# A change to a kernel

A Trainium2 kernel in raw Bass. Each change is traced through the code before it is run; then its result is given, and at the end why.

## The inputs

From the reference program:

~~~python
D_MODEL = 1024
BATCH = 1
SEQ = 256
DEPTH = 2
DEC_BATCH = 8
DEC_SEQ = 4
PAST_LEN = 2048
PAGE_SIZE = 128
N_BRANCH = 4
BRANCH_WIDTH = D_MODEL // N_BRANCH
EPS = 1e-6
GLA_HEADS = 4
GLA_HEAD_K = BRANCH_WIDTH // GLA_HEADS // 2
GLA_HEAD_V = BRANCH_WIDTH // GLA_HEADS
GLA_GATE_RANK = 16
GLA_GATE_TAU = 16.0
GLA_CHUNK = 32
MLA_HEADS = 4
MLA_NOPE_DIM = 64
MLA_ROPE_DIM = 32
MLA_V_DIM = BRANCH_WIDTH // MLA_HEADS
MLA_Q_LORA = 256
MLA_KV_LORA = 128
ROPE_THETA = 10000.0
Q_BLOCK = 128
RWKV_HEADS = 4
RWKV_HEAD = BRANCH_WIDTH // RWKV_HEADS
RWKV_DECAY_LORA = 64
RWKV_A_LORA = 64
RWKV_GATE_LORA = 128
RWKV_LN_EPS = 64e-5
MLSTM_HEADS = 4
MLSTM_HEAD_QK = BRANCH_WIDTH // MLSTM_HEADS
MLSTM_HEAD_V = BRANCH_WIDTH // MLSTM_HEADS
MLSTM_CHUNK = 64
MEM_LEN = 256
CA_HEADS = 4
CA_HEAD_DIM = D_MODEL // CA_HEADS
D_FF = 2816
CONV_W = 3
GLA_SIZES = (GLA_HEADS * GLA_HEAD_K, GLA_HEADS * GLA_HEAD_K, GLA_HEADS * GLA_HEAD_V, GLA_GATE_RANK, GLA_HEADS * GLA_HEAD_V)
~~~

The reference program's inputs, by name, type and shape:

~~~text
x_prompt: float32 [1, 256, 1024]
x_sample: float32 [8, 4, 1024]
mem_prompt: float32 [1, 256, 1024]
cache_ckv: float32 [2, 160, 128, 128]
cache_kpe: float32 [2, 160, 128, 32]
page_table: int32 [8, 16]
cache_mem_k: float32 [2, 8, 256, 4, 256]
cache_mem_v: float32 [2, 8, 256, 4, 256]
state_gla: float32 [2, 8, 4, 32, 64]
state_rwkv: float32 [2, 8, 4, 64, 64]
state_rwkv_shift: float32 [2, 8, 1024]
state_mlstm_c: float32 [2, 8, 4, 64, 64]
state_mlstm_n: float32 [2, 8, 4, 64]
state_mlstm_m: float32 [2, 8, 4]
state_conv: float32 [2, 8, 2, 2816]
norm_pre_mix: float32 [2, 1024]
norm_post_mix: float32 [2, 1024]
norm_pre_ca: float32 [2, 1024]
norm_post_ca: float32 [2, 1024]
norm_pre_ffn: float32 [2, 1024]
norm_post_ffn: float32 [2, 1024]
w_in: float32 [2, 1024, 7352]
gla_w_gate2: float32 [2, 16, 128]
gla_b_gate: float32 [2, 128]
gla_norm: float32 [2, 64]
mla_norm_q: float32 [2, 256]
mla_norm_kv: float32 [2, 128]
mla_w_uq: float32 [2, 256, 384]
mla_w_uk: float32 [2, 4, 128, 64]
mla_w_uv: float32 [2, 4, 128, 64]
rwkv_mu: float32 [2, 1024]
rwkv_w0: float32 [2, 256]
rwkv_w2: float32 [2, 64, 256]
rwkv_a0: float32 [2, 256]
rwkv_a2: float32 [2, 64, 256]
rwkv_g2: float32 [2, 128, 256]
rwkv_k_k: float32 [2, 256]
rwkv_k_a: float32 [2, 256]
rwkv_r_k: float32 [2, 4, 64]
rwkv_ln_w: float32 [2, 256]
rwkv_ln_b: float32 [2, 256]
mlstm_i_bias: float32 [2, 4]
mlstm_f_bias: float32 [2, 4]
mlstm_norm: float32 [2, 256]
w_branch: float32 [2, 4, 256, 1024]
w_out: float32 [2, 1024, 1024]
ca_norm_mem: float32 [2, 1024]
ca_w_q: float32 [2, 1024, 1024]
ca_w_k: float32 [2, 1024, 1024]
ca_w_v: float32 [2, 1024, 1024]
ca_w_o: float32 [2, 1024, 1024]
ffn_w_up: float32 [2, 1024, 5632]
ffn_conv_w: float32 [2, 3, 2816]
ffn_conv_b: float32 [2, 2816]
ffn_w_down: float32 [2, 2816, 1024]
~~~

## The kernel

This version passes the check below. Parts that the changes do not touch are left out, as marked.

~~~python
from contextlib import ExitStack
import numpy as np
import concourse.bass as bass
from concourse import mybir
F32 = mybir.dt.float32
I32 = mybir.dt.int32
ALU = mybir.AluOpType
ACT = mybir.ActivationFunctionType
AX = mybir.AxisListType
P = 128
D = 1024
KD = D // P
L = 2
TP, NB, TS = 256, 8, 4
NS = NB * TS
N = TP + NS
PAGES, PAGE = 16, 128
KV_SLOTS = 4
# ... lines 19 to 22 left out
MEM = 256
CH = 64
NCH = TP // CH
TT = [(0, 128), (128, 128), (256, NS)]
EXT = 1 + TP + NB * (1 + TS)
EXC = 2 + TP + NB * (2 + TS)
NEG = -1e30
DECAY = float(np.exp(-0.5))
SCALE_MLA = 96.0 ** -0.5
SCALE_CA = 256.0 ** -0.5
# ... lines 33 to 46 left out
    _v += _n
NMAT = _v
# ... lines 49 to 55 stand in the diff
NCON = _v
SLOT = 16
RING = 5
GEMM_BANKS = 4
def plan():
    tiles, at = [], 0
    def add(stage, index, n, reader, hold=False):
        nonlocal at
        tiles.append((stage, index, at, n, reader))
        if not hold:
            at += n
# ... lines 67 to 77 left out
    for half in range(2):
# ... lines 79 to 99 left out
STAGES = {
# ... lines 101 to 105 left out
                     "post_ffn_done"),
    "gla_tensor": ("gla_z", "gla_turned", "gla_att", "gla_ds", "gla_o", "gla_ss"),
# ... lines 108 to 114 stand in the diff
    "mlstm_scalar": ("ml_log", "ml_exp", "ml_sq", "ml_r"),
    "mlstm_vector": ("ml_abs", "ml_rows", "ml_gw", "ml_k", "ml_h", "ml_c", "ml_state", "ml_done"),
# ... lines 117 to 122 left out
def program(nc, t_in, t_out):
    with ExitStack() as ctx:
# ... lines 125 to 127 left out
        def S(name):
            name = SERIES.get(name, name)
            if name not in sems:
                sems[name] = ctx.enter_context(nc.semaphore(name))
            return sems[name]
        def at(name, n=1):
            return S(name), n + PLACE.get(name, 0)
# ... lines 135 to 139 left out
        X = sb("x_residual", [P, KD, N])
        H = sb("h_normed", [P, KD, N])
        O = sb("o_branches", [P, KD, N])
        SQ = sb("squares", [P, KD, N])
# ... lines 144 to 150 left out
        ps = ctx.enter_context(nc.psum_tensor("banks", [P, 8, 512], F32))
        def carve(word, *shape):
            n = int(np.prod(shape))
            assert word + n <= WORK, (word, n)
            a = work[:, word:word + n]
            if len(shape) == 2:
                a = a.rearrange("p (a b) -> p a b", a=shape[0])
            elif len(shape) == 3:
                a = a.rearrange("p (a b c) -> p a b c", a=shape[0], b=shape[1])
            return a, word + n
        def C(name, n=None, rows=P, r0=0):
            n = {"ident": P, "ones": P}.get(name, 1) if n is None else n
            return con[r0:r0 + rows, CON[name]:CON[name] + n]
# ... lines 164 to 167 left out
        ident = C("ident")
        eps, eps_r, one = C("eps"), C("eps_r"), C("one")
        kv, kr, w0 = [], [], 0
# ... lines 171 to 176 left out
        g_t1, w0 = carve(g0, N)
        g_t2, w0 = carve(w0, N)
        g_t3, w0 = carve(w0, N)
        g_cum, w0 = carve(w0, N)
        g_eb, w0 = carve(w0, N)
        g_enb, w0 = carve(w0, N)
        g_ebe, w0 = carve(w0, N)
        g_q, w0 = carve(w0, N)
        g_k, w0 = carve(w0, N)
        g_ke, w0 = carve(w0, N)
        g_ktok, w0 = carve(w0, 3, P)
        g_att, w0 = carve(w0, 3, 512)
        sqf = SQ[:, :, :].rearrange("p a b -> p (a b)")
        g_vb = sqf[:, 0:4 * NB * 64].rearrange("p (h n) -> p h n", h=4)
        g_st, w0 = carve(w0, NCH + 1, 64)
        g_ra, w0 = carve(w0, 2, N)
        g_s0, w0 = carve(w0, NB, 64)
        g_s1, _ = carve(g0, NB, 64)
        m_cqn, w0 = carve(g0, 2, N)
        m_qn, w0 = carve(w0, 2, N)
        m_rr, w0 = carve(w0, 2, N)
        m_ta, w0 = carve(w0, N)
        m_tb, w0 = carve(w0, N)
        m_kt, _ = carve(g0, 4, 512)
        m_ck, w0 = carve(w0, N)
        m_cktok, w0 = carve(w0, 3, P)
# ... lines 203 to 223 stand in the diff
        l_ie, w0 = carve(w0, EXT)
        l_me, w0 = carve(w0, EXT)
        l_b, w0 = carve(w0, N)
        l_nm, w0 = carve(w0, N)
        l_g, w0 = carve(w0, N)
        L_WE, L_EM, L_WI, L_SO = 0, N, 2 * N, 2 * N + NS
        l_rows, w0 = carve(w0, 2 * N + NS + NB)
        l_mo, w0 = carve(w0, 1 + NB)
        l_m0, w0 = carve(w0, NB)
        l_gw, w0 = carve(w0, 24)
        l_kw, w0 = carve(w0, 3, 256)
        l_w, w0 = carve(w0, 4, 416)
        l_vb, w0 = carve(w0, 4, NB * 64)
        l_c0, w0 = carve(w0, 2, NB * 64)
        l_n0, w0 = carve(w0, 2, NB)
        l_nbc, w0 = carve(w0, 2, NB, 64)
        l_so, w0 = carve(w0, 2, NB)
        l_qw, w0 = carve(w0, 2, NS)
        l_den, w0 = carve(w0, 2, N)
        l_h, w0 = carve(w0, 2, N)
        l_r, w0 = carve(w0, 2, N)
        l_cp, w0 = carve(w0, 2, 64)
        l_np, w0 = carve(w0, 2)
        r_tw, w0 = carve(0, N)
        r_sg, w0 = carve(w0, N)
        r_s, w0 = carve(w0, 2, N)
        r_a, w0 = carve(w0, 2, N)
        r_g, w0 = carve(w0, 2, N)
        r_kk, w0 = carve(w0, 2, N)
        r_t, w0 = carve(w0, 2, N)
        r_cs, w0 = carve(w0, 2, N)
        r_csx, w0 = carve(w0, 2, N)
        r_cse, w0 = carve(w0, 2, N)
        r_rk, w0 = carve(w0, 2, N)
        r_al, w0 = carve(w0, 2, N)
        r_be, w0 = carve(w0, 2, N)
        r_ka, w0 = carve(w0, 2, N)
        r_rh, w0 = carve(w0, 2, N)
        r_bo, w0 = carve(w0, 2, N)
        r_d = work[:, w0 - 5 * 2 * N:w0 - 5 * 2 * N + 8 * (EXT - 1)].rearrange("p (a b) -> p a b", a=8)
        r_tok, w0 = carve(w0, 4, 256)
        r_at, w0 = carve(w0, 4, P)
        r_tm, w0 = carve(w0, 4, P)
        r_tt, w0 = carve(w0, 4, P)
        r_x, w0 = carve(w0, 4, P)
        r_off, w0 = carve(w0, 4, P)
        r_bt, w0 = carve(w0, 4, P)
        r_rb, w0 = carve(w0, 4, P)
        r_rkm, w0 = carve(w0, 4, P)
        r_bv, w0 = carve(w0, 256)
        r_gt, w0 = carve(w0, 2, P)
        r_u, w0 = carve(w0, 256)
        r_st, w0 = carve(w0, 2, 64)
        r_s0, w0 = carve(w0, 2, NB * 64)
# ... lines 278 to 281 left out
        c_mem, w0 = carve(0, KD, MEM)
        c_mkt, w0 = carve(w0, KD, MEM)
        c_mv, w0 = carve(w0, 2, D)
        c_kv = []
# ... lines 286 to 299 stand in the diff
        f_s, w0 = carve(w0, KF, 2 * NB)
        f_o, w0 = carve(w0, KF, 2 * (1 + NB))
        def per_batch(ap, n):
            return ap.rearrange("p (b t) -> p b t", t=n)
        def smp(ap):
            return per_batch(ap[:, TP:N], TS)
# ... lines 306 to 326 left out
        def dma(eng, name, dst, src):
            dq[name] = dq.get(name, 0) + 16
            eng.dma_start(dst, src).then_inc(S(name), 16)
        with nc.Block() as block:
            @block.sync
            def _(sp):
                sp.dma_start(con[:, :], t_in["const"]).then_inc(S("load_once"), 16)
                sp.dma_start(X[:, :, :], t_in["x"]).then_inc(S("load_once"), 16)
                sp.dma_start(pages[:, :], t_in["pages"]).then_inc(S("load_once"), 16)
                sp.wait_ge(*at("load_once", 48))
        with nc.Fori(0, L) as layer:
# ... lines 338 to 347 left out
            with nc.Block() as block:
                @block.sync
                def _(sp):
                    def slot(s):
                        if s >= RING:
                            sp.wait_ge(*at("gemm_done", slot_done(s - RING)))
                        src = t_in["w"][bass.ds(layer, 1), s].rearrange("o p a -> (o p) a")
# ... lines 355 to 361 stand in the diff
                            full = S(f"kv_full{b % KV_SLOTS}")
                            src = t_in["pool_ckv"][bass.ds(layer, 1), bass.ds(page, 1)].rearrange("o g p a -> (o g p) a")
                            sp.dma_start(kv[b % KV_SLOTS][:, p, :], src).then_inc(full, 16)
                            src = t_in["pool_kpe"][bass.ds(layer, 1), bass.ds(page, 1)].rearrange("o g p a -> (o g p) a")
                            r = slice(32 * (p % 4), 32 * (p % 4) + 32)
                            sp.dma_start(kr[b % KV_SLOTS][r, p // 4, :], src).then_inc(full, 16)
# ... lines 368 to 379 left out
                def _(pool):
# ... lines 381 to 411 left out
                    for i in range(2 * NB):
                        if i >= 4:
                            pool.wait_ge(*at("ca_ss_s", i - 3) if i < 4 + NB else at("ca_o_s", i - 3 - NB))
                        src = t_in["mem_k" if i < NB else "mem_v"][bass.ds(layer, 1), i % NB].rearrange("o p a -> (o p) a")
                        dma(pool, f"ca_full{i % 4}", c_kv[i % 4][:, :], src)
                        if i == 3:
# ... lines 418 to 424 stand in the diff
                    dma(pool, "stores_conv", dram_out("conv_ps"), f_o[:, :, :])
                    pool.wait_ge(*at("stores_conv", 16))
                @block.tensor
                def _(pe):
                    mm = nc.tensor.matmul
                    def add(out, lhs, rhs):
                        return mm(out, lhs, rhs, start=False, stop=True, skip_group_check=True)
                    def put(out, lhs, rhs):
                        return mm(out, lhs, rhs, start=True, stop=True, skip_group_check=True)
                    def turn(out, in_):
                        k = in_.shape[0]
                        return nc.tensor.transpose(out, in_, ident[0:k, 0:k])
# ... lines 437 to 534 left out
                    put(ps[:, 3, 0:N], C("ones"), SQ[:, 4, :]).then_inc(S("mla_ss"), 1)
# ... lines 536 to 550 left out
                    for qt in range(2):
# ... lines 552 to 560 left out
                        for b in range(qt + 1):
                            for h in range(4):
                                last = turn(ps[:, 4 + b, h * P:(h + 1) * P], m_p[:, h, b * P:(b + 1) * P])
                        last.then_inc(S("mla_pt"), 1)
                        pe.wait_ge(*at("mla_ptc", qt + 1))
                        for h in range(4):
                            for b in range(qt + 1):
                                last = mm(ps[:, 6, h * P:(h + 1) * P], m_cktok[:, b, :], m_pt[:, b, h, :],
# ... lines 569 to 633 stand in the diff
                        last = put(ps[hb:hb + 64, h // 2, 0:N], M("uv", h * 64, (h + 1) * 64), m_ol[:, h, :])
# ... lines 635 to 637 left out
                    for i, (c0, n) in enumerate(TT):
# ... lines 639 to 831 left out
                    pe.wait_ge(*at("mixed", KD))
# ... lines 833 to 847 left out
                    for qt in range(2):
# ... lines 849 to 859 left out
                        for h in range(4):
                            for j in range(2):
                                d = 2 * h + j
                                for b in range(2):
                                    last = mm(ps[:, 6 + d // 4, d % 4 * P:(d % 4 + 1) * P], c_mv[:, b, d * P:(d + 1) * P],
# ... lines 865 to 896 stand in the diff
                    sum_squares("pre_ffn")
                    pe.wait_ge(*at("pre_ffn_done"))
                    for g, t in tiles_of("ffn_a", "ffn_g"):
                        gemm(g, lambda k: H[:, k, :])
# ... lines 901 to 905 left out
                def _(act):
                    step = Steps(act, "act_step")
                    A = nc.scalar.activation
                    def copy(out, in_, signal=None):
                        step(A(out, in_, ACT.Copy), signal)
                    def wait(name, n=1):
                        act.wait_ge(*at(name, n))
# ... lines 913 to 955 left out
                    for qt in range(2):
                        nk = (qt + 1) * P
                        wait("mla_max", qt + 1)
                        for h in range(4):
                            step(A(m_p[:, h, 0:nk], ps[:, h, 0:nk], ACT.Exp, bias=m_nm[:, h:h + 1], scale=SCALE_MLA,
                                   accum_out=m_sum[:, h:h + 1]), "mla_p" if h == 3 else None)
                        wait("mla_pt", qt + 1)
                        for b in range(qt + 1):
                            copy(m_pt[:, b, :, :], ps[:, 4 + b, :].rearrange("p (h t) -> p h t", h=4),
# ... lines 965 to 982 stand in the diff
                    step(A(l_t[0:4, :], l_t[0:4, :], ACT.Exp))
                    step(A(l_t[0:4, :], l_t[0:4, :], ACT.Ln, bias=one[0:4, :]), "ml_log")
                    wait("ml_rows")
                    step(A(l_rows[0:4, :], l_rows[0:4, :], ACT.Exp), "ml_exp")
# ... lines 987 to 1051 left out
                    wait("mixed", KD)
# ... lines 1053 to 1072 left out
                    for qt in range(2):
                        wait("ca_max", qt + 1)
                        for h in range(4):
                            step(A(c_p[:, h, :], ps[:, h, 0:MEM], ACT.Exp, bias=c_nm[:, h:h + 1], scale=SCALE_CA,
                                   accum_out=c_sum[:, h:h + 1]), "ca_p" if h == 3 else None)
                        wait("ca_pt", qt + 1)
                        copy(c_pt, ps[:, 4:6, :].rearrange("p b (h t) -> p b h t", h=4), "ca_ptc")
# ... lines 1080 to 1090 stand in the diff
                    wait("post_ca_done")
                    squares("pre_ffn", X[:, :, :])
# ... lines 1093 to 1111 left out
                def _(dve):
                    step = Steps(dve, "dve_step")
                    v = nc.vector
                    def wait(name, n=1):
                        dve.wait_ge(*at(name, n))
                    def tt(out, a, b, op, signal=None):
                        step(v.tensor_tensor(out, a, b, op), signal)
                    def ts(out, a, s1, s2, op0, op1=None, signal=None):
                        if op1 is None:
                            step(v.tensor_scalar(out, a, s1, None, op0), signal)
                        else:
                            step(v.tensor_scalar(out, a, s1, s2, op0, op1), signal)
                    def stt(out, a, s, b, op0, op1, signal=None):
                        step(v.scalar_tensor_tensor(out, a, s, b, op0, op1), signal)
                    def copy(out, in_, signal=None):
                        step(v.tensor_copy(out, in_), signal)
                    def fill(out, value, signal=None):
                        step(v.memset(out, value), signal)
                    MUL, ADD, SUB, MAX, MIN = ALU.mult, ALU.add, ALU.subtract, ALU.max, ALU.min
# ... lines 1131 to 1188 left out
                    for r in (32, 64, 96):
                        copy(m_kp[r:r + 32, :], m_kp[0:32, :], "mla_norm" if r == 96 else None)
                    wait("mla_q")
                    copy(m_qn, ps[:, 2:4, 0:N])
                    tt(m_ta, ps[:, 4, 0:N], C("cos", N), MUL)
                    tt(m_tb, ps[:, 5, 0:N], C("sin", N), MUL)
# ... lines 1195 to 1209 stand in the diff
                        step(v.tensor_reduce(m_mx[:, :], ps[:, 0:4, 0:nk], AX.X, MAX))
                        ts(m_nm, m_mx, -SCALE_MLA, None, MUL, signal="mla_max")
                        wait("mla_p", qt + 1)
                        step(v.reciprocal(m_rec, m_sum))
# ... lines 1214 to 1255 stand in the diff
                    stt(l_t[0:4, :], l_x[0:4, :], -1.0, l_x[0:4, :], MUL, MIN, "ml_abs")
                    fill(l_fe[0:4, :], NEG)
                    fill(l_ie[0:4, :], 0.0)
                    ts(ext_prompt(l_ie[0:4]), PR[0:4, MIX1, 0:TP], V("i_bias", 0, 4), None, ADD)
                    ts(ext_sample(l_ie[0:4]), smp(PR[0:4, MIX1, :]), V("i_bias", 0, 4), None, ADD)
# ... lines 1261 to 1422 left out
                    for g, t in tiles_of("up"):
# ... lines 1424 to 1428 left out
                        if n:
                            tt(PR[:, d, :], PR[:, d, :], RS[:, :], ADD, "mixed" if n == 3 else None)
                    normed("mem", c_mem, c_mem, MEM)
                    residual("post_mix")
                    normed("pre_ca", H, X)
# ... lines 1434 to 1461 stand in the diff
                    for k in range(KF + 1):
# ... lines 1463 to 1474 left out
                        if k >= 1:
# ... lines 1476 to 1479 left out
                            c, src = f_c[:, j % 2, :], ps[:, g % GEMM_BANKS, :]
# ... lines 1481 to 1491 left out
        with nc.Block() as block:
            @block.sync
            def _(sp):
                sp.dma_start(t_out["y"], X[:, :, :]).then_inc(S("store_y"), 16)
                sp.wait_ge(S("store_y"), 16)
# ... lines 1497 to 1502 left out
def constants():
    c = np.zeros((P, NCON), np.float32)
    def put(name, a):
        c[:a.shape[0], CON[name]:CON[name] + a.shape[1]] = a
    i = np.arange(P)
    row, col = i[:, None], i[None, :]
# ... lines 1509 to 1517 left out
    for j in range(6):
# ... lines 1519 to 1521 left out
        if j == 0:
            put("level0", later.T * 1.0)
    put("bias_tok", np.where(col <= row, 0.0, NEG))
    m = np.zeros((P, 416))
# ... lines 1526 to 1535 stand in the diff
        c[h, at:at + 64] = 1
    put("batch", (np.arange(NS)[:, None] // TS == np.arange(NB)[None, :]) * 1.0)
    half = 16
    freq = (np.float32(10000.0) ** (-np.arange(half, dtype=np.float32) / np.float32(half))).astype(np.float32)
    pos = np.concatenate([np.arange(TP), PAGES * PAGE + np.arange(NS) % TS]).astype(np.float32)
    ang = (pos[None, :] * freq[:, None]).astype(np.float32).astype(np.float64)
    put("cos", np.tile(np.cos(ang), (8, 1)))
    put("sin", np.tile(np.concatenate([-np.sin(ang), np.sin(ang)]), (4, 1)))
# ... lines 1544 to 1550 left out
def col(a, n):
# ... lines 1552 to 1562 left out
    kr = w[:, o_mla + 384:o_mla + 416]
# ... lines 1564 to 1567 left out
    tok = np.concatenate([w[:, 256:512], w[:, o_ml + 512:o_ml + 768]], 1)
# ... lines 1569 to 1583 left out
def kernel(**inputs):
# ... lines 1585 to 1602 left out
    for name, src in (("w0", "rwkv_w0"), ("a0", "rwkv_a0"), ("k_k", "rwkv_k_k"), ("k_a", "rwkv_k_a"), ("ln_w", "rwkv_ln_w"),
                      ("ln_b", "rwkv_ln_b"), ("ml_norm", "mlstm_norm"), ("norm_q", "mla_norm_q")):
# ... lines 1605 to 1646 left out
    t_in = {k: nc.dram_tensor("in_" + k, t.shape, mybir.dt.from_np(t.dtype), kind="ExternalInput").ap()
# ... lines 1648 to 1653 left out
    tok = lambda t: t.transpose(0, 2, 1)
# ... lines 1655 to 1659 left out
    mm = tok(o["ml_m_ps"])
# ... lines 1661 to 1671 left out
~~~

## The check

Each version is built for the chip and then run in the instruction-level simulator with its race detector on. The run must end, and the outputs must be finite and agree with the reference within bounds. A version can fail by a data race, a semaphore race, a deadlock, NaN or inf, wrong values, a read of memory that it has not written, or a refusal by the build. The simulator fills memory that was never written with NaN and refuses most reads of bytes that still belong to an earlier tile.

## Change 1, to the kernel above

~~~diff
--- before.py
+++ after.py
@@ -49,7 +49,7 @@
 _v, CON = 0, {}
 for _name, _n in (("ident", 128), ("ones", 128), ("blk64", 128), ("upper", 128), ("strict", 128), ("upper_s", NS),
                   ("strict_s", NS), ("level", 6 * 128), ("level0", 128), ("bias_tok", 128), ("bias_m", 416),
-                  ("bias_own", NS), ("bias_own_t", 128), ("sel_h", 4 * 128), ("sel_p", 2 * 128), ("batch", NB), ("cos", N), ("sin", N),
+                  ("bias_own", 128), ("sum_own", 64), ("mem_own", NB), ("sel_h", 4 * 128), ("sel_p", 2 * 128), ("batch", NB), ("cos", N), ("sin", N),
                   ("reset", N), ("reset_m", N), ("eps", 1), ("eps_r", 1), ("one", 1), ("kk_b", 1)):
     CON[_name] = _v
     _v += _n
@@ -108,7 +108,7 @@
     "gla_scalar": ("gla_log", "gla_exp", "gla_sq", "gla_r"),
     "gla_vector": ("gla_abs", "gla_cum", "gla_k", "gla_kt", "gla_attm", "gla_state", "gla_done"),
     "mla_tensor": ("mla_ss", "mla_q", "mla_ql", "mla_own", "mla_o"),
-    "ca_vector": ("ca_sub_s", "ca_pn_s", "ca_pts"),
+    "ca_sample": ("ca_po", "ca_oc_s"),
     "mla_scalar": ("mla_sq", "mla_r", "mla_qlc", "mla_done"),
     "mla_vector": ("mla_norm", "mla_qn", "mla_qs", "mla_own_max"),
     "mlstm_tensor": ("ml_turned", "ml_num", "ml_mean", "ml_ds", "ml_ss"),
@@ -203,21 +203,27 @@
         m_kp, w0 = carve(w0, N)
         m_qp, w0 = carve(w0, N)
         m_ql, w0 = carve(w0, 4, N)
-        m_qls, w0 = carve(w0, P)
-        m_qps, w0 = carve(w0, P)
+        m_qz, w0 = carve(w0, 64 * NB + 48)
+        m_qpz, w0 = carve(w0, 64 * NB)
         m_ol, w0 = carve(w0, 4, N)
         m_mx, w0 = carve(w0, 4)
         m_nm, w0 = carve(w0, 4)
         m_sum, w0 = carve(w0, 4)
         m_rec, w0 = carve(w0, 4)
+        m_top, w0 = carve(w0, NB // 2)
+        m_otop, w0 = carve(w0, NB // 2)
         m_p = sqf[:, 0:1024].rearrange("p (h s) -> p h s", h=4)
         m_pt = sqf[:, 1024:2048].rearrange("p (b h t) -> p b h t", b=2, h=4)
-        m_ps = [sqf[:, i * 512:(i + 1) * 512].rearrange("p (b g c) -> p b g c", b=2, c=16) for i in range(2)]
-        m_po = sqf[0:NS, 1024:1024 + P]
-        m_cm = sqf[:, 1152:1152 + P]
-        m_dg = sqf[:, 1280:1280 + P]
-        m_rc = sqf[:, 1408:1408 + P]
-        m_m = sqf[:, 1536:1540]
+        m_ps = sqf[:, 0:512]
+        m_pts = sqf[:, 512:1024].rearrange("p (i r) -> p i r", i=4)
+        m_own = sqf[:, 1024:1024 + P]
+        m_po = sqf[:, 1152:1152 + NS]
+        m_pot = sqf[0:NS, 1280:1280 + P]
+        m_os = sqf[0:64, 1408:1408 + P]
+        m_row = sqf[0:1, 1536:1536 + P]
+        m_tops = sqf[0:1, 1664:1664 + NS]
+        m_sums = sqf[:, 1700:1702]
+        m_recs = sqf[0:64, 1702:1703]
         l_x, w0 = carve(0, N)
         l_t, w0 = carve(w0, N)
         l_fe, w0 = carve(w0, EXT)
@@ -286,14 +292,15 @@
         for i in range(4):
             a, w0 = carve(w0, 2 * D)
             c_kv.append(a)
-        c_pts, w0 = carve(w0, NB, 2, 16)
+        c_pts, w0 = carve(w0, NB, 2, P)
         c_mx, w0 = carve(w0, 8)
-        c_nm, w0 = carve(w0, 4)
+        c_nm, w0 = carve(w0, 8)
         c_sum, w0 = carve(w0, 8)
         c_rec, w0 = carve(w0, 8)
         c_p = sqf[:, 0:1024].rearrange("p (h s) -> p h s", h=4)
         c_pt = sqf[:, 1024:2048].rearrange("p (b h t) -> p b h t", b=2, h=4)
         c_ps = sqf[:, 0:NB * MEM].rearrange("p (b s) -> p b s", b=NB)
+        c_po = sqf[:, NB * MEM:NB * MEM + 256]
         f_f, w0 = carve(0, KF, N)
         f_a, w0 = carve(w0, 2, EXC)
         f_c, w0 = carve(w0, 2, EXC - 2)
@@ -355,7 +362,7 @@
                         sp.dma_start(ring[:, s % RING, :], src).then_inc(S(f"slot_full{s % RING}"), 16)
                     def cache(b):
                         if b >= KV_SLOTS:
-                            sp.wait_ge(*at("mla_pv", (b - KV_SLOTS) // 2 + 1))
+                            sp.wait_ge(*at("mla_pv", b - KV_SLOTS + 1))
                         for p in range(PAGES):
                             page = sp.value_load(pages[0:1, b * PAGES + p:b * PAGES + p + 1],
                                                  min_val=0, max_val=POOL - 1)
@@ -418,7 +425,7 @@
                             read_done(pool, "mem_v")
                             dma(pool, "stores_mem", dram_out("mem_kt"), c_mkt[:, :, :])
                             dma(pool, "stores_mem", dram_out("mem_v"), c_mv[:, :, :])
-                    pool.wait_ge(*at("ca_oc", 3))
+                    pool.wait_ge(*at("ca_oc_s"))
                     pool.wait_ge(*at("stores_mem", 32))
                     dma(pool, "load_conv", f_s[:, :, :], dram("conv"))
                     pool.wait_ge(*at("conv_state", KF))
@@ -569,65 +576,76 @@
                                           start=b == 0, stop=b == qt)
                         last.then_inc(S("mla_ol"), 1)
                     pe.wait_ge(*at("mla_qs"))
-                    put(ps[:, 7, 0:NS], m_qls, m_ck[:, TP:N])
-                    add(ps[:, 7, 0:NS], m_qps[0:32, :], m_kp[0:32, TP:N])
-                    add(ps[:, 7, 0:NS], ident, C("bias_own", NS))
-                    put(ps[0:NS, 7, P:2 * P], m_ck[:, TP:N], m_qls)
-                    add(ps[0:NS, 7, P:2 * P], m_kp[0:32, TP:N], m_qps[0:32, :])
-                    add(ps[0:NS, 7, P:2 * P], ident[0:NS, 0:NS], C("bias_own_t", P, NS)).then_inc(S("mla_own"), 1)
-                    def page_turns(b, j):
+                    def q_rows(b, k):
+                        c = 64 * b + 48 - 16 * k
+                        return m_qz[:, c:c + 64]
+                    for b in range(NB):
+                        out = ps[64 * (b % 2):64 * (b % 2) + 64, 7, NS * (b // 2):NS * (b // 2) + NS]
+                        mm(out, q_rows(b, 0), m_ck[:, TP:N], start=b < 2, stop=False, skip_group_check=True)
+                        add(out, m_qpz[0:32, 64 * b:64 * b + 64], m_kp[0:32, TP:N])
+                    add(ps[:, 7, 0:P], ident, C("bias_own", P)).then_inc(S("mla_own"), 1)
+                    def turns(b, j):
                         n = 4 * b + j
                         if j == 0:
                             pe.wait_ge(*at(f"kv_full{b % KV_SLOTS}", 32 * PAGES * (b // KV_SLOTS + 1)))
                         if n >= 2:
                             pe.wait_ge(*at("pages_copied", n - 1))
                         for i in range(4):
-                            last = turn(ps[:, 4 + n % 2, i * P:(i + 1) * P], kv[b % KV_SLOTS][:, 4 * j + i, :])
+                            last = turn(ps[:, 4 + n % 2, i * P:(i + 1) * P], kv[b % KV_SLOTS][:, 4 * i + j, :])
                         last.then_inc(S("pages_turned"), 1)
-                    def page_scores(b, j):
-                        q = m_qls[:, 16 * b:16 * b + 16]
+                    def scores(b, j):
+                        out = ps[64 * (b % 2):64 * (b % 2) + 64, b // 2, :]
+                        if j == 0:
+                            mm(out, m_qpz[:, 64 * b:64 * b + 64], kr[b % KV_SLOTS].rearrange("p i s -> p (i s)"), start=True, stop=False)
                         pe.wait_ge(*at("pages_copied", 4 * b + j + 1))
-                        if b % 2 == 0 and b and j == 0:
-                            pe.wait_ge(*at("mla_taken", b // 2))
-                        for k in range(4):
-                            c = 64 * b + 16 * j
-                            last = mm(ps[:, k, c:c + 16], m_kt[:, j, k * P:(k + 1) * P], q, start=j == 0, stop=False,
-                                      skip_group_check=True)
+                        last = mm(out, q_rows(b, j), m_kt[:, j, :], start=False, stop=j == 3)
                         last.then_inc(S("page_scores"), 1)
-                        if j == 3:
-                            for k in range(4):
-                                r = slice(32 * k, 32 * k + 32)
-                                for i in range(4):
-                                    c = 64 * b + 16 * i
-                                    last = add(ps[:, k, c:c + 16], kr[b % KV_SLOTS][r, i, :], m_qps[r, 16 * b:16 * b + 16])
-                            last.then_inc(S("mla_ss_s"), 1)
+                    def maxima(g):
+                        pe.wait_ge(*at("mla_top", g + 1))
+                        turn(ps[0:1, 7, 0:P], m_top[:, g:g + 1]).then_inc(S("mla_topt"), 1)
+                    def maxima_back(g):
+                        pe.wait_ge(*at("mla_max_s", g + 1))
+                        turn(ps[:, 7, P:P + 1], m_row).then_inc(S("mla_maxt"), 1)
                     def attend(g):
                         pe.wait_ge(*at("mla_p_s", g + 1))
-                        pt, c = m_ps[g % 2], slice(32 * g, 32 * g + 32)
-                        for p in range(PAGES):
-                            mm(ps[:, 6, 256 + 32 * g:256 + 32 * g + 32], C("ones"), pt[:, :, p, :], start=p == 0, stop=False)
-                        mm(ps[:, 6, 256 + 32 * g:256 + 32 * g + 32], C("ones", P, NS), m_po[:, c], start=False, stop=True)
+                        for i in range(4):
+                            turn(ps[:, 6, i * P:(i + 1) * P], m_ps[:, i * P:(i + 1) * P])
+                        turn(ps[0:NS, 7, 2 * P:3 * P], m_po).then_inc(S("mla_pt_s"), 1)
+                        pe.wait_ge(*at("mla_pts", g + 1))
+                        put(ps[0:64, 7, 384:385], C("sum_own", 64), m_sums[:, 0:1])
+                        add(ps[0:64, 7, 384:385], C("sum_own", 64), m_sums[:, 1:2])
                         for b in (2 * g, 2 * g + 1):
-                            out = ps[:, 7, 256 + 16 * b:256 + 16 * b + 16]
+                            f = b % 2
+                            out = ps[32 * f:32 * f + 16, 7, P:2 * P]
                             for p in range(PAGES):
-                                mm(out, kv[b % KV_SLOTS][:, p, :], pt[:, b % 2, p, :], start=p == 0, stop=False)
-                            last = mm(out, m_cktok[0:NS, 2, :], m_po[:, 16 * b:16 * b + 16], start=False, stop=True)
-                        last.then_inc(S("mla_pv"), 1)
-                    for g in range(NB // 2):
-                        for b in (2 * g, 2 * g + 1):
-                            for j in range(4):
-                                page_turns(b, j)
-                                if j:
-                                    page_scores(b, j - 1)
-                            page_scores(b, 3)
-                        if g:
-                            attend(g - 1)
-                        pe.wait_ge(*at("mla_cmax", g + 1))
-                        turn(ps[:, 6, 0:P], m_cm).then_inc(S("mla_cmt"), 1)
-                        pe.wait_ge(*at("mla_diag", g + 1))
-                        r = slice(32 * g, 32 * g + 32)
-                        put(ps[:, 6, P:P + 32], C("ones", P, 32, 32 * g), m_dg[r, r]).then_inc(S("mla_mbc"), 1)
-                    attend(NB // 2 - 1)
+                                r = 64 * f + 16 * (p % 4)
+                                mm(out, m_pts[:, p // 4, r:r + 16], kv[b % KV_SLOTS][:, p, :], start=p == 0, stop=False)
+                            last = mm(out, m_pot[:, 64 * f:64 * f + 16], m_cktok[0:NS, 2, :], start=False, stop=True)
+                            last.then_inc(S("mla_pv"), 1)
+                    def outputs(g):
+                        pe.wait_ge(*at("mla_os", g + 1))
+                        turn(ps[:, 7, 0:64], m_os).then_inc(S("mla_ot"), 1)
+                    for b in range(NB):
+                        g = b // 2 - 1
+                        turns(b, 0)
+                        for j in range(4):
+                            if j < 3:
+                                turns(b, j + 1)
+                            scores(b, j)
+                            if b % 2 == 0 and g >= 0:
+                                if j == 0:
+                                    maxima(g)
+                                if j == 1:
+                                    maxima_back(g)
+                            elif b % 2 and g >= 0 and j == 0:
+                                outputs(g)
+                        if b % 2 == 0 and g >= 0:
+                            attend(g)
+                    g = NB // 2 - 1
+                    maxima(g)
+                    maxima_back(g)
+                    attend(g)
+                    outputs(g)
                     pe.wait_ge(*at("mla_ols", NB // 2))
                     for h in range(4):
                         hb = 64 * (h % 2)
@@ -865,32 +883,43 @@
                                               c_pt[:, b, h, :], start=b == 0, stop=b == 1)
                         last.then_inc(S("ca_o"), 1)
                     pe.wait_ge(*at("ca_oc", 2))
-                    for b in range(NB):
-                        pe.wait_ge(*at(f"ca_full{b % 4}", 16 * (b // 4 + 1)))
-                        k_t = c_kv[b % 4].rearrange("p (a s) -> p a s", a=KD)
-                        for h in range(4):
-                            for j in range(2):
-                                last = mm(ps[32 * h:32 * h + 32, b // 2, b % 2 * MEM:(b % 2 + 1) * MEM], O[:, 2 * h + j, TP:N],
-                                          k_t[:, 2 * h + j, :], start=j == 0, stop=j == 1)
-                        last.then_inc(S("ca_ss_s"), 1)
-                    pe.wait_ge(*at("ca_pn_s"))
-                    for b in range(NB):
-                        for s in range(2):
-                            c = b % 2 * 256 + s * P
-                            last = turn(ps[:, 4 + b // 2, c:c + P], c_ps[:, b, s * P:(s + 1) * P])
-                    last.then_inc(S("ca_pt_s"), 1)
-                    pe.wait_ge(*at("ca_pts"))
+                    def mem_scores(g):
+                        for b in (2 * g, 2 * g + 1):
+                            pe.wait_ge(*at(f"ca_full{b % 4}", 16 * (b // 4 + 1)))
+                            k_t = c_kv[b % 4].rearrange("p (a s) -> p a s", a=KD)
+                            for h in range(4):
+                                for j in range(2):
+                                    last = mm(ps[32 * h:32 * h + 32, g, b % 2 * MEM:(b % 2 + 1) * MEM], O[:, 2 * h + j, TP:N],
+                                              k_t[:, 2 * h + j, :], start=j == 0, stop=j == 1)
+                            last.then_inc(S("ca_ss_s"), 1)
+                    def mem_turns(g):
+                        pe.wait_ge(*at("ca_pn_s", g + 1))
+                        for b in (2 * g, 2 * g + 1):
+                            for s in range(2):
+                                c = b % 2 * 256 + s * P
+                                last = turn(ps[:, 4 + g, c:c + P], c_ps[:, b, s * P:(s + 1) * P])
+                        last.then_inc(S("ca_pt_s"), 1)
+                    for g in range(NB // 2):
+                        mem_scores(g)
+                        if g:
+                            mem_turns(g - 1)
+                    mem_turns(NB // 2 - 1)
                     for b in range(NB):
                         i = NB + b
+                        pe.wait_ge(*at("ca_pts", b // 2 + 1))
                         pe.wait_ge(*at(f"ca_full{i % 4}", 16 * (i // 4 + 1)))
                         v_b = c_kv[i % 4].rearrange("p (s d) -> p s d", s=2)
-                        for d in range(8):
-                            h, c = d // 2, (b * 8 + d) * TS
-                            for s in range(2):
-                                last = mm(ps[:, 0, c:c + TS], v_b[:, s, d * P:(d + 1) * P], c_pts[:, b, s, h * TS:(h + 1) * TS],
-                                          start=s == 0, stop=s == 1)
+                        for s in range(2):
+                            for h in range(4):
+                                r = slice(32 * h, 32 * h + 32)
+                                last = mm(ps[r, 0, 0:256], c_pts[:, b, s, r], v_b[:, s, 256 * h:256 * h + 256],
+                                          start=b == 0 and s == 0, stop=b == NB - 1 and s == 1)
                         last.then_inc(S("ca_o_s"), 1)
-                    pe.wait_ge(*at("ca_oc", 3))
+                    pe.wait_ge(*at("ca_po"))
+                    for j in range(2):
+                        last = turn(ps[:, 1, j * P:(j + 1) * P], c_po[:, j * P:(j + 1) * P])
+                    last.then_inc(S("ca_ot"), 1)
+                    pe.wait_ge(*at("ca_oc_s"))
                     for g, t in tiles_of("ca_o"):
                         gemm(g, lambda k: H[:, k, :])
                     sum_squares("post_ca")
@@ -965,18 +994,21 @@
                                  "mla_ptc" if b == qt else None)
                         wait("mla_ol", qt + 1)
                         copy(m_ol[:, :, qt * P:(qt + 1) * P], ps[:, 6, :].rearrange("p (h t) -> p h t", h=4), "mla_olc")
-                    for g in range(NB // 2):
-                        for b in (2 * g, 2 * g + 1):
-                            for j in range(4):
-                                n = 4 * b + j
-                                wait("pages_turned", n + 1)
-                                if b:
-                                    wait("page_scores", n - 3)
-                                copy(m_kt[:, j, :], ps[:, 4 + n % 2, :], "pages_copied")
-                        wait("mla_sub", g + 1)
-                        step(A(m_ps[g % 2], m_ps[g % 2], ACT.Exp, scale=SCALE_MLA))
-                        c = slice(32 * g, 32 * g + 32)
-                        step(A(m_po[:, c], m_po[:, c], ACT.Exp, scale=SCALE_MLA), "mla_p_s")
+                    def exps(g):
+                        wait("mla_nm", g + 1)
+                        step(A(m_ps, ps[:, g, :], ACT.Exp, bias=m_top[:, g:g + 1], scale=SCALE_MLA, accum_out=m_sums[:, 0:1]))
+                        step(A(m_po, m_own[:, NS * g:NS * g + NS], ACT.Exp, bias=m_top[:, g:g + 1], scale=SCALE_MLA,
+                               accum_out=m_sums[:, 1:2]), "mla_p_s")
+                    for b in range(NB):
+                        for j in range(4):
+                            n = 4 * b + j
+                            wait("pages_turned", n + 1)
+                            if b:
+                                wait("page_scores", n - 3)
+                            copy(m_kt[:, j, :], ps[:, 4 + n % 2, :], "pages_copied")
+                        if b % 2 == 0 and b:
+                            exps(b // 2 - 1)
+                    exps(NB // 2 - 1)
                     wait("mla_o")
                     copy(O[:, 2:4, :], ps[:, 0:2, 0:N], "mla_done")
                     wait("ml_abs")
@@ -1080,11 +1112,16 @@
                         wait("ca_o", qt + 1)
                         copy(H[:, :, qt * P:(qt + 1) * P].rearrange("p (a d) t -> p a d t", a=2),
                              ps[:, 6:8, :].rearrange("p a (d t) -> p a d t", d=4), "ca_oc")
-                    wait("ca_sub_s")
-                    step(A(c_ps, c_ps, ACT.Exp, scale=SCALE_CA), "ca_p_s")
+                    for g in range(NB // 2):
+                        wait("ca_max_s", g + 1)
+                        for b in (2 * g, 2 * g + 1):
+                            step(A(c_ps[:, b, :], ps[:, g, b % 2 * MEM:(b % 2 + 1) * MEM], ACT.Exp, bias=c_nm[:, b:b + 1],
+                                   scale=SCALE_CA, accum_out=c_sum[:, b:b + 1]), "ca_p_s" if b % 2 else None)
                     wait("ca_o_s", NB)
-                    copy(H[:, :, TP:N].rearrange("p d (b t) -> p d b t", t=TS),
-                         ps[:, 0, 0:NB * 8 * TS].rearrange("p (b d t) -> p d b t", b=NB, d=8), "ca_oc")
+                    copy(c_po, ps[:, 0, 0:256], "ca_po")
+                    wait("ca_ot")
+                    copy(H[:, :, TP:N].rearrange("p (h j) t -> p j h t", j=2),
+                         ps[:, 1, 0:256].rearrange("p (j h t) -> p j h t", j=2, h=4), "ca_oc_s")
                     into("ca_o", O)
                     squares("post_ca", O[:, :, :])
                     rstd("post_ca")
@@ -1195,15 +1232,17 @@
                     tt(m_qp, m_ta, m_tb, ADD)
                     copy(m_cktok[:, 0:2, :], ps[:, 6, 0:2 * P].rearrange("p (a b) -> p a b", a=2))
                     copy(m_cktok[0:NS, 2, :], ps[0:NS, 6, 2 * P:3 * P], "mla_qn")
-                    def by_head(a):
-                        return a.rearrange("p (b h t) -> p b h t", b=NB, h=4)
+                    qpz = m_qpz.rearrange("p (b k q) -> p b k q", b=NB, k=4)
+                    fill(m_qz, 0.0)
+                    fill(m_qpz, 0.0)
                     for h in range(4):
-                        copy(by_head(m_qps)[0:32, :, h, :], smp(m_qp)[32 * h:32 * h + 32])
-                    for r in (32, 64, 96):
-                        copy(m_qps[r:r + 32], m_qps[0:32])
+                        copy(qpz[0:32, :, 0, TS * h:TS * h + TS], smp(m_qp)[32 * h:32 * h + 32])
+                    for k in range(1, 4):
+                        copy(qpz[32 * k:32 * k + 32, :, k, :], qpz[0:32, :, 0, :])
                     wait("mla_qlc")
                     for h in range(4):
-                        copy(by_head(m_qls)[:, :, h, :], smp(m_ql[:, h, :]), "mla_qs" if h == 3 else None)
+                        copy(m_qz[:, 0:64 * NB].rearrange("p (b z) -> p b z", b=NB)[:, :, 48 + TS * h:48 + TS * h + TS],
+                             smp(m_ql[:, h, :]), "mla_qs" if h == 3 else None)
                     for qt in range(2):
                         nk = (qt + 1) * P
                         wait("mla_s", qt + 1)
@@ -1214,42 +1253,34 @@
                         tt(m_p[:, :, 0:nk], m_p[:, :, 0:nk],
                            m_rec.rearrange("p (h o) -> p h o", o=1).broadcast_to([P, 4, nk]), MUL, "mla_pn")
                     wait("mla_own")
-                    fill(m_cm, 0.0)
-                    step(v.tensor_reduce(m_m[:, 0:1], ps[:, 7, 0:NS], AX.X, MAX), "mla_own_max")
-                    def scaled(g):
-                        wait("mla_pv", g + 1)
-                        c = slice(32 * g, 32 * g + 32)
-                        step(v.reciprocal(m_rc[:, c], ps[:, 6, 256 + 32 * g:256 + 32 * g + 32]))
-                        view = lambda x: x.rearrange("p (b h t) -> p h b t", b=2, h=4)
+                    copy(m_own, ps[:, 7, 0:P])
+                    step(v.tensor_reduce(m_otop, ps[:, 7, 0:P].rearrange("p (g k) -> p g k", k=NS), AX.X, MAX), "mla_own_max")
+                    fill(m_os, 0.0)
+                    for g in range(NB // 2):
+                        wait("page_scores", 8 * g + 8)
+                        step(v.tensor_reduce(m_top[:, g:g + 1], ps[:, g, :], AX.X, MAX))
+                        tt(m_top[:, g:g + 1], m_top[:, g:g + 1], m_otop[:, g:g + 1], MAX, "mla_top")
+                        wait("mla_topt", g + 1)
+                        step(v.tensor_reduce(m_tops.rearrange("p (f q) -> p f q", f=2),
+                                             ps[0:1, 7, 0:P].rearrange("p (f k q) -> p f q k", f=2, k=4), AX.X, MAX))
+                        copy(m_row.rearrange("p (f k q) -> p f k q", f=2, k=4),
+                             m_tops.rearrange("p (f o q) -> p f o q", f=2, o=1).broadcast_to([1, 2, 4, 16]), "mla_max_s")
+                        wait("mla_maxt", g + 1)
+                        ts(m_top[:, g:g + 1], ps[:, 7, P:P + 1], -SCALE_MLA, None, MUL, signal="mla_nm")
+                        wait("mla_pt_s", g + 1)
+                        if g:
+                            wait("mla_pv", 2 * g)
+                        copy(m_pot, ps[0:NS, 7, 2 * P:3 * P])
+                        copy(m_pts, ps[:, 6, :].rearrange("p (i r) -> p i r", i=4), "mla_pts")
+                        wait("mla_pv", 2 * g + 2)
+                        step(v.reciprocal(m_recs, ps[0:64, 7, 384:385]))
+                        ts(m_os[0:16], ps[0:16, 7, P:2 * P], m_recs[0:16], None, MUL)
+                        ts(m_os[32:48], ps[32:48, 7, P:2 * P], m_recs[32:48], None, MUL, signal="mla_os")
+                        wait("mla_ot", g + 1)
                         j = TP + 2 * TS * g
-                        tt(m_ol[:, :, j:j + 2 * TS].rearrange("p h (b t) -> p h b t", b=2),
-                           view(ps[:, 7, 256 + 32 * g:256 + 32 * g + 32]), view(m_rc[:, c]), MUL, "mla_ols")
-                    for g in range(NB // 2):
-                        c, r = slice(32 * g, 32 * g + 32), slice(32 * g, 32 * g + 32)
-                        wait("mla_ss_s", 2 * g + 2)
-                        if g >= 2:
-                            wait("mla_pv", g - 1)
-                        for b in range(2):
-                            pt = m_ps[g % 2][:, b, :, :]
-                            c0 = 128 * g + 64 * b
-                            copy(pt.rearrange("p (j k) c -> p k j c", k=4),
-                                 ps[:, 0:4, c0:c0 + 64].rearrange("p k (j c) -> p k j c", c=16), "mla_taken" if b else None)
-                        if g:
-                            scaled(g - 1)
-                        step(v.tensor_reduce(m_cm[:, c].rearrange("p (b c) -> p b c", b=2), m_ps[g % 2].rearrange("p b g c -> p b c g"), AX.X, MAX),
-                             "mla_cmax")
-                        wait("mla_cmt", g + 1)
-                        step(v.tensor_reduce(m_m[r, 1:2], ps[r, 6, 0:P], AX.X, MAX))
-                        tt(m_m[r, 2:3], m_m[r, 1:2], m_m[r, 0:1], MAX)
-                        ts(m_dg[r, r], ident[r, r], m_m[r, 2:3], None, MUL, signal="mla_diag")
-                        wait("mla_mbc", g + 1)
-                        copy(m_rc[:, c], ps[:, 6, P:P + 32])
-                        for b in range(2):
-                            c0 = 32 * g + 16 * b
-                            pt, bc16 = m_ps[g % 2][:, b, :, :], m_rc[:, c0:c0 + 16].rearrange("p (o c) -> p o c", o=1)
-                            tt(pt, pt, bc16.broadcast_to([P, PAGES, 16]), SUB)
-                        tt(m_po[:, c], ps[0:NS, 7, P + 32 * g:P + 32 * g + 32], m_rc[0:NS, c], SUB, "mla_sub")
-                    scaled(NB // 2 - 1)
+                        copy(m_ol[:, :, j:j + 2 * TS].rearrange("p h (f t) -> p h f t", f=2),
+                             ps[:, 7, 0:64].rearrange("p (f r) -> p f r", f=2)[:, :, 0:16].rearrange("p f (h t) -> p h f t", h=4),
+                             "mla_ols")
                     wait("mla_done")
                     wait("load_ml", 48)
                     ts(l_x[0:4, :], PR[0:4, MIX2, :], V("f_bias", 0, 4), None, ADD)
@@ -1434,28 +1465,26 @@
                     for qt in range(2):
                         wait("ca_s", qt + 1)
                         step(v.tensor_reduce(c_mx[:, 0:4], ps[:, 0:4, 0:MEM], AX.X, MAX))
-                        ts(c_nm, c_mx[:, 0:4], -SCALE_CA, None, MUL, signal="ca_max")
+                        ts(c_nm[:, 0:4], c_mx[:, 0:4], -SCALE_CA, None, MUL, signal="ca_max")
                         wait("ca_p", qt + 1)
                         step(v.reciprocal(c_rec[:, 0:4], c_sum[:, 0:4]))
                         tt(c_p, c_p, c_rec[:, 0:4].rearrange("p (h o) -> p h o", o=1).broadcast_to([P, 4, MEM]), MUL, "ca_pn")
-                    wait("ca_ss_s", NB)
-                    wait("ca_oc", 2)
-                    sc = ps[:, 0:4, :].rearrange("p k (b s) -> p (k b) s", b=2)
-                    step(v.tensor_reduce(c_mx[:, :], sc, AX.X, MAX))
-                    tt(c_ps, sc, c_mx.rearrange("p (b o) -> p b o", o=1).broadcast_to([P, NB, MEM]), SUB, "ca_sub_s")
-                    wait("ca_p_s")
-                    step(v.tensor_reduce(c_sum[:, :], c_ps, AX.X, ADD))
-                    step(v.reciprocal(c_rec, c_sum))
-                    tt(c_ps, c_ps, c_rec.rearrange("p (b o) -> p b o", o=1).broadcast_to([P, NB, MEM]), MUL, "ca_pn_s")
-                    wait("ca_pt_s")
-                    for b in range(NB):
-                        src = ps[:, 4 + b // 2, b % 2 * 256:(b % 2 + 1) * 256].rearrange("p (s h k) -> p s h k", s=2, h=4)
-                        copy(c_pts[:, b].rearrange("p s (h t) -> p s h t", h=4), src[:, :, :, b * TS:(b + 1) * TS],
-                             "ca_pts" if b == NB - 1 else None)
+                    for g in range(NB // 2):
+                        b2 = slice(2 * g, 2 * g + 2)
+                        wait("ca_ss_s", 2 * g + 2)
+                        step(v.tensor_reduce(c_mx[:, b2], ps[:, g, :].rearrange("p (b s) -> p b s", b=2), AX.X, MAX))
+                        ts(c_nm[:, b2], c_mx[:, b2], -SCALE_CA, None, MUL, signal="ca_max_s")
+                        wait("ca_p_s", g + 1)
+                        step(v.reciprocal(c_rec[:, b2], c_sum[:, b2]))
+                        tt(c_rec[:, b2], c_rec[:, b2], C("mem_own", NB)[:, b2], MUL)
+                        tt(c_ps[:, b2, :], c_ps[:, b2, :], c_rec[:, b2].rearrange("p (b o) -> p b o", o=1).broadcast_to([P, 2, MEM]),
+                           MUL, "ca_pn_s")
+                        wait("ca_pt_s", g + 1)
+                        copy(c_pts[:, b2, :, :], ps[:, 4 + g, :].rearrange("p (b s r) -> p b s r", b=2, s=2), "ca_pts")
                     residual("post_ca")
                     normed("pre_ffn", H, X)
                     wait("load_conv", 16)
-                    wait("ca_oc", 3)
+                    wait("ca_oc_s")
                     for i in range(2):
                         fill(f_a[:, i, 0:2], 0.0, "conv_halo")
                     g_tiles = tiles_of("ffn_g")
@@ -1526,10 +1555,12 @@
     m[:, 0:128] = m[:, 256:384] = np.where(row <= col, 0.0, NEG)
     m[:NS, 384:416] = np.where(same4 & (r4 <= c4), 0.0, NEG)
     put("bias_m", m)
-    k = np.arange(NS)[None, :]
-    own = np.where((k // TS == row // 16) & (k % TS <= row % TS), 0.0, NEG)
-    put("bias_own", own)
-    put("bias_own_t", own.T)
+    half, part, tok = row // 64, row // 16 % 4, row % TS
+    group, key = np.arange(P)[None, :] // NS, np.arange(P)[None, :] % NS
+    put("bias_own", np.where((part == 0) & (key // TS == 2 * group + half) & (key % TS <= tok), 0.0, NEG))
+    col = np.arange(64)[None, :]
+    put("sum_own", ((half == col // 32) & (row % 16 == col % 16)) * 1.0)
+    put("mem_own", (row % NS // TS == np.arange(NB)[None, :]) * 1.0)
     for h in range(4):
         c[h, CON["sel_h"] + h * P:CON["sel_h"] + (h + 1) * P] = 1
         at = CON["sel_p"] + h // 2 * P + h % 2 * 64
~~~

### Trace

1. Hunks in order.
- Constants: `bias_own` becomes 128 wide, `bias_own_t` goes, `sum_own` (64) and `mem_own` (8) arrive.
- Series: `ca_vector` goes, `ca_sample` = (`ca_po`, `ca_oc_s`) arrives.
- Buffers: `m_qz` (560), `m_qpz` (512), `m_top`, `m_otop`; new views in `sqf`; `c_pts` becomes 2048 words, `c_nm` 8, `c_po` 256.
- Sync: `cache` waits `mla_pv` b-3. Pool: waits `ca_oc_s`.
- PE: own scores in bank 7, page scores in bank b//2, transposes in banks 6 and 7, output transposed back; memory attention split by g, output in bank 0, transpose in bank 1.
- ACT: `exps`, per-g memory exps, `c_po`.
- DVE: query packing, softmax chain, memory chain.
- `constants()`: new masks.

2. Query windows. `c = 64 * b + 48 - 16 * k`, width 64; data of b lies at 64b+48..64b+63. For k=0 the window is 64b+48..64b+111, so data is at offset 0 and the next batch's begins at 64b+112, outside. For k=3 the window begins at 64b, data at offset 48. At b=7, k=0 it ends at 560, the buffer's size. `fill(m_qz, 0.0)` covers all 560. Nothing is unwritten.

3. Do page and rope parts agree? `turns(b, j)` places page 4i+j at columns i*P. `kr` holds page p at rows 32*(p%4), column block p//4, so page 4i+k is in row block k. `m_qpz` rows 32k carry only column block k, by `qpz[32 * k:32 * k + 32, :, k, :]`. Score row 16k+q therefore gets both parts of page 4i+k. The kr matmul has start=True and N=512, one bank; it follows the `kv_full` wait in `turns(b, 0)`.

4. Own scores. b=0 starts on quadrants 0 and 1, b=1 on 2 and 3; b=2..7 use start=False at fresh columns, whose bits are clear, so they overwrite. The second add and the bias accumulate. Mask: row half f, part 0, key//4 == 2*group+half matches b = 2g+f. Rows of parts 1 to 3 hold NEG, finite.

5. Scores accumulation. b even writes rows 0..63 of bank b//2, b odd rows 64..127. Starts clear different quadrants. Each group is contiguous apart from matmuls and transposes into banks 4/5, 6 and 7. Does `maxima` in bank 7 disturb it? No, the bank differs.

6. Bank 7 as a chain for g. `mla_top` to PE, row in columns 0..127; `mla_topt` to DVE, `mla_max_s` back; column 128 written, `mla_maxt`, DVE reads, `mla_nm`; ACT; PE writes columns 256..383, `mla_pt_s`; DVE copies both, `mla_pts`; sums and PV; DVE waits `mla_pv` 2g+2, reads; `mla_os`; PE writes columns 0..63; `mla_ot`; DVE reads. The next `mla_top` is later on DVE. PE and DVE never overlap there, and ACT does not touch bank 7. The own copy precedes the first `mla_top`.

7. Does the sum survive? The put at column 384 starts on quadrants 0 and 1 and its add follows directly. PV starts then clear bits only, so the data stay. `sum_own` gathers row%16 == col%16 in each half, placing values at 0..15 and 32..47, where PV outputs start at 32f.

8. PV. `r = 64 * f + 16 * (p % 4)` with block p//4 selects page p. The own term uses part 0 of `m_pot`. `m_os` rows not written come from `fill(m_os, 0.0)`. The transpose gives columns 32f+4h+t; the DVE copy reads (f, 0:16) as h, t and lands at TP+8g+4f+t. Correct order.

9. Deadlock by hand. b=0,1: no tail work; page_scores reaches 8. b=2: turns 8, 9, scores 8, then `maxima(0)`; DVE has page_scores 8. `maxima_back(0)` follows. ACT copies n=8..11 (waits page_scores 5..8), then `exps(0)`, which has `mla_nm` 1. `attend(0)` follows scores 11, which need pages_copied 12. All met. b=3, j=0: `outputs(0)`. DVE then waits page_scores 16. b=6 and 7 repeat it with g=2; the tail does g=3 in the order top, row, exps, attend, outputs. Cache b=4 waits pv 1, given at b=2; b=7 waits pv 4, given at b=4. No cycle.

10. Reused SBUF. `exps(g)` rewrites `m_ps`, `m_po` and `m_sums` after `mla_nm` g+1, which DVE gives after waiting `mla_pv` 2g; PE read them before. `m_pts` has `wait("mla_pv", 2 * g)`. `m_top` is scaled after `mla_topt`. `m_own` lies over `m_pt`, whose PE readers precede `mla_own`. `m_tops` ends at 1696, `m_sums` is 1700..1701, `m_recs` 1702.

11. Softmax: parts share a maximum through (f k q) reduced over k and broadcast back, so partial sums are compatible. Transposes take fp32; `m_row` uses a 1 by 1 identity.

12. Memory attention. Bank g, columns (b%2)*256. ACT exps wait `ca_max_s`; DVE takes `ca_p_s` g+1. Is removed `wait("ca_oc", 2)` missed? PE waits `ca_oc` 2 before `ca_ss_s`, so it is implied. `c_sum` and `c_nm` reuse is ordered by `ca_p` and `ca_max_s`. `mem_own` zeroes foreign rows, so accumulating all batches into rows 32h gives each row its own batch. Starts for h lie in four quadrants. Bank 0 is rewritten only after `ca_pts` 1, after both readers.

13. `c_po` occupies 2048..2303, the last words of 2304. Bank 1 has columns 128j+32h+t; the copy reads (j h t) into H index 2h+j. `ca_po` is 1 and `ca_oc_s` 2 in one ACT series, with `ca_ot` between. Pool loads conv state after that and after the memory stores, so c_kv and c_mv are finished.

14. Constants: `half` is reassigned before the rope tables; `col` is narrowed to 64 for `sum_own` and no printed line of `constants()` after that uses it. Lines 1544 to 1550 are left out.

15. Space: MLA grows by 824 words and `c_pts` by 1792 against `WORK`. The value of `WORK` and the kv carve are left out, so the total cannot be formed. The wider `m_qz`/`m_qpz` cover old GLA words such as `g_ra` and the head of `g_s0`; GLA store waits are unprinted, but the same MLA start already overwrites `g_s1`.

16. Weighing: no fault is found. The remaining risk is unseen space and unseen semaphore handling. The riskiest access is the reuse of bank 7 by PE and DVE; `pe.wait_ge(*at("mla_top", g + 1))` closes it between groups. The forecast is that the version passes.

Verdict before the run: it passes the check (chance of passing: 77 in 100).

### Result

The version passed the check.

## Why change 1 passed

A near version failed with a data race:

~~~text
PsumBankConflict: PSUM bank conflict (core 0): Activation READ(banks) and the earlier PE WRITE(banks) both use PSUM bank 6, partitions 0-31, and nothing orders them: the earlier instruction is PE instruction #385 and engine Activation is only synchronized with PE instructions through #376.
Prior Instruction I-4167 :  PE Matmult out=[dt.float32@banks_set+3136:[[4096, 64], [1, 32]]] in=[dt.float32@work_set+12800:[[17500, 128], [1, 32]], dt.float32@work_set+15248:[[17500, 128], [1, 64]]] start_tensor_calc=False stop_tensor_calc=False tile_size=(128, 64) tile_position=(0, 0) 
[cut]
~~~

From that version to this one:

~~~diff
--- before.py
+++ after.py
@@ -426,5 +426,5 @@
                             dma(pool, "stores_mem", dram_out("mem_kt"), c_mkt[:, :, :])
                             dma(pool, "stores_mem", dram_out("mem_v"), c_mv[:, :, :])
-                    pool.wait_ge(*at("ca_oc", 3))
+                    pool.wait_ge(*at("ca_oc_s"))
                     pool.wait_ge(*at("stores_mem", 32))
                     dma(pool, "load_conv", f_s[:, :, :], dram("conv"))
@@ -581,8 +581,8 @@
                         return m_qz[:, c:c + 64]
                     for b in range(NB):
-                        out = ps[64 * (b % 2):64 * (b % 2) + 64, 6, NS * (b // 2):NS * (b // 2) + NS]
+                        out = ps[64 * (b % 2):64 * (b % 2) + 64, 7, NS * (b // 2):NS * (b // 2) + NS]
                         mm(out, q_rows(b, 0), m_ck[:, TP:N], start=b < 2, stop=False, skip_group_check=True)
                         add(out, m_qpz[0:32, 64 * b:64 * b + 64], m_kp[0:32, TP:N])
-                    add(ps[:, 6, 0:P], ident, C("bias_own", P)).then_inc(S("mla_own"), 1)
+                    add(ps[:, 7, 0:P], ident, C("bias_own", P)).then_inc(S("mla_own"), 1)
                     def turns(b, j):
                         n = 4 * b + j
@@ -1254,6 +1254,6 @@
                            m_rec.rearrange("p (h o) -> p h o", o=1).broadcast_to([P, 4, nk]), MUL, "mla_pn")
                     wait("mla_own")
-                    copy(m_own, ps[:, 6, 0:P])
-                    step(v.tensor_reduce(m_otop, ps[:, 6, 0:P].rearrange("p (g k) -> p g k", k=NS), AX.X, MAX), "mla_own_max")
+                    copy(m_own, ps[:, 7, 0:P])
+                    step(v.tensor_reduce(m_otop, ps[:, 7, 0:P].rearrange("p (g k) -> p g k", k=NS), AX.X, MAX), "mla_own_max")
                     fill(m_os, 0.0)
                     for g in range(NB // 2):
@@ -1485,5 +1485,5 @@
                     normed("pre_ffn", H, X)
                     wait("load_conv", 16)
-                    wait("ca_oc", 3)
+                    wait("ca_oc_s")
                     for i in range(2):
                         fill(f_a[:, i, 0:2], 0.0, "conv_halo")
~~~

The easiest place to break was the bank for the own-token scores. After `pe.wait_ge(*at("mla_qs"))`, which DVE signals, nothing printed makes PE wait for ACT's last `copy(m_ol[:, :, qt * P:(qt + 1) * P], ps[:, 6, :]...`. Writing `out = ps[64 * (b % 2):64 * (b % 2) + 64, 7, ...` keeps these scores off bank 6. Later bank 6 writes in `attend` wait on `mla_p_s`, which ACT signals after that copy.

The near version used bank 6. Its message shows a PE write at offset 3136 = 6*512 + 64, so b=4. The other operands agree: 15248 - 12800 = 2448 is the distance from `m_ck[:, TP:N]` to `q_rows(4, 0)`. ACT was synchronized only through PE #376, likely the end of the `mla_ol` group, and the write is #385. The ACT read is likely the qt=1 copy; the cut message does not print it.

The deciding rule comes from the message and the PSUM page: two engines may not touch one bank and quadrant unordered.

The near version also kept `wait("ca_oc", 3)`, while the printed memory-sample copy signals `ca_oc_s`; that wait would likely never be met (not run).

On a chip. No chip run of this version is shown, and a pass in the simulator leaves that open.

The trace in hindsight. The forecast was right. Step 6 decided it with "ACT does not touch bank 7", but it checked only the PE and DVE chain. It never asked whether ACT's bank 6 copy could meet the own-score writes, the race the near version had. Step 13 covered the `ca_oc_s` renaming.

Step 15 left space open and rested on left-out lines. The message's row of 17500 words allows a recount: `m_ck[:, TP:N]` at 12800 puts `g0` at 10240, so MLA ends at 17192; the printed memory carves reach 16416. Both fit, and the pass agrees. Unseen semaphore handling and GLA store waits are settled for the checker only.

To carry over. When PE writes are added or moved to another PSUM bank, list the last access to that bank, read or write, on every other engine and find what orders PE behind it; a wait on DVE's `mla_qs` does not order PE behind ACT's copy.
